# A change to a kernel

A Trainium2 kernel in raw Bass. Each change is traced through the code before it is run; then its result is given, and at the end why.

## The inputs

From the reference program:

~~~python
D_MODEL = 1024
BATCH = 1
SEQ = 512
DEPTH = 1
CHUNK = 64
Q_BLOCK = 128
A_HEADS = 8
A_HEAD_DIM = 64
A_WIDTH = A_HEADS * A_HEAD_DIM
B_HEADS = 8
B_Q_RANK = 256
B_KV_RANK = 128
B_NOPE = 64
B_ROPE = 32
B_V_DIM = 64
B_WIDTH = B_HEADS * B_V_DIM
ROPE_BASE = 10000.0
FFN_HIDDEN = 2816
NORM_EPS = 1e-6
NEG_INF = -1e30
IN_SIZES = (A_WIDTH, A_WIDTH, A_WIDTH, A_HEADS, B_Q_RANK, B_KV_RANK, B_ROPE, D_MODEL, D_MODEL)
IN_WIDTH = 3 * A_WIDTH + A_HEADS + B_Q_RANK + B_KV_RANK + B_ROPE + 2 * D_MODEL
NSA_HEADS = 16
NSA_KV_GROUPS = 2
NSA_HEADS_PER_GROUP = NSA_HEADS // NSA_KV_GROUPS
NSA_HEAD_DIM = 64
CMP_BLOCK = 32
CMP_STRIDE = 16
CMP_HIDDEN = 256
SLC_BLOCK = 64
SLC_TOPN = 16
WINDOW = 512
ROPE_THETA = 500000.0
ROPE_DIM = NSA_HEAD_DIM // 4
FORCED_SCORE = 1.0e4
RET_HEADS = 8
RET_KEY_DIM = 64
RET_VAL_DIM = 128
RET_CHUNK = 128
RET_ROPE_THETA = 10000.0
D_FF = 2816
EPS = 1e-6
GN_EPS = 1e-5
NEG_INF_2 = -1e30
NSA_Q_W = NSA_HEADS * NSA_HEAD_DIM
D_IN = sum(IN_WIDTHS)
def setup_inputs(seed=0):
    out = dict(first_inputs(seed))
    for name, value in second_inputs(seed + 1).items():
        if name != "x":
            out[name + "_2"] = value
    return out
def setup_inputs(seed=0):
    import zlib
    import numpy as np
    out = dict(_drawn_inputs(seed))
    spreads = {}
    factors = {'q_a_norm_g': 8.0,
     'kv_a_norm_g': 6.924,
     'b_gate': 8.0,
     'ffn1_norm_2': 5.867,
     'mix_norm_2': 4.389,
     'cmp_pos_emb_2': 52.201,
     'ret_gn_gain_2': 23.613,
     'ffn2_norm_2': 20.52,
     'final_norm_2': 22.416}
    for name, (base, spread) in spreads.items():
        noise = np.random.default_rng([zlib.crc32(name.encode()), seed]).standard_normal(out[name].shape)
        drawn = base * np.exp(spread * noise) if base else spread * noise
        out[name] = __import__('jax').numpy.asarray(drawn.astype(out[name].dtype))
    for name, factor in factors.items():
        out[name] = (out[name] * factor).astype(out[name].dtype)
    return out
~~~

## The kernel

This version passes the check below. Parts that the changes do not touch are left out, as marked.

~~~python
from contextlib import ExitStack
import numpy as np
import concourse.bass as bass
from concourse import mybir
P = 128
D = 1024
S = 512
KT = D // P
TB = S // P
FF = 2816
FT = FF // P
RING = 4
# ... lines 13 to 52 left out
def build_program(nc, stream, xt, cols, tables, rows, decays, pos, w2, out):
    top = ExitStack()
    with top:
# ... lines 56 to 133 left out
        def mm3(to, a_hi, a_lo, b_hi, b_lo, start=True, stop=True):
# ... lines 135 to 137 left out
        def mm2(to, both, first, second, start=True, stop=True):
            nc.tensor.matmul(to, both, first, start=start, stop=False, skip_group_check=True)
            return nc.tensor.matmul(to, both, second, start=False, stop=stop, skip_group_check=True)
        def tile_chunk(slot, to, b_hi, b_lo, at=0, tiles=KT, normed=None):
# ... lines 142 to 180 left out
        def joint_gains(dve):
# ... lines 182 to 186 left out
            nc.vector.tensor_scalar(weights, weights, EPS, None, ALU.add).then_inc(gains_made, 1)
# ... lines 188 to 191 left out
        ffn_sems = {k: sem(f"ffn_{k}") for k in ("scaled", "silu", "product", "hi", "lo", "x", "done")}
# ... lines 193 to 216 left out
        def feed_forward(name, factor, gain, source_done, banks_free, joint=None, closing=None, opened=None):
# ... lines 218 to 273 left out
            def pe_part(pe):
# ... lines 275 to 347 left out
                def down(j, k, start, stop, i=0, n=0):
                    pe.wait_ge(s["lo"], k + (b + 3))
                    slot = ready(pe, first_down, j, i, n)
                    for o in (range(KT) if stop else DOWN_ORDER):
# ... lines 352 to 358 left out
                        if stop and o < KT - 1:
                            last.then_inc(s["done"], 1)
# ... lines 361 to 377 left out
                for o in range(KT):
# ... lines 379 to 384 left out
                    if o < KT - 1:
                        end.then_inc(s["done"], 1)
# ... lines 387 to 544 left out
            def dve_part(dve):
# ... lines 546 to 552 left out
                for k in range(1, KT):
# ... lines 554 to 556 left out
                    nc.vector.tensor_tensor(total_sq, squares[:, 0, :] if k == 1 else total_sq, squares[:, k % 4, :],
                                            ALU.add).then_inc(m["added"], 1)
# ... lines 559 to 577 left out
                def joined(to, bank, n):
                    nc.vector.tensor_tensor(to, banks[bank][:, 0:H], snaps[:, n], ALU.add).then_inc(c["gated"], 1)
                def seven(i, q, more):
# ... lines 581 to 606 left out
                    if joint and q == 1 and more:
                        dve.wait_ge(f["square"], i + 1)
                        dve.wait_ge(f["added"], i + 1)
                        nc.vector.tensor_tensor(fin_r[:], banks[3][:], fin_r[:], ALU.add).then_inc(f["added"], 1)
# ... lines 611 to 650 left out
                for k in range(KT):
                    if k < KT - 1:
                        dve.wait_ge(s["done"], done_before + k + 1)
                    else:
                        finished(dve, first_down, FT - 1)
                    nc.vector.scalar_tensor_tensor(x[:, k, :], banks[k][:], factor, x[:, k, :],
                                                   ALU.mult, ALU.add).then_inc(s["x"], 1)
# ... lines 658 to 681 left out
            def squares_to(dve, k):
# ... lines 683 to 685 left out
                nc.vector.tensor_tensor(total_sq, squares[:, 0, :] if k == 1 else total_sq, squares[:, k % 4, :],
                                        ALU.add).then_inc(m["added"], 1)
            def pool_part(pool):
# ... lines 689 to 691 left out
                def sums(i, q):
                    pool.wait_ge(raw_in[q], 32 * i + (raw_loaded + 32))
                    a11, a12, a21, a22 = (raw_of(n, i, q) for n in (S2, S4, S3, S1))
                    nc.gpsimd.tensor_tensor(a22, a21, a22, ALU.add).then_inc(c["sum"], 1)
# ... lines 696 to 837 left out
        def attention(q_raw, k_raw, v_raw, y_tile, scale, latent, fg):
# ... lines 839 to 951 left out
            def joined(dve, h):
# ... lines 953 to 955 left out
                nc.vector.tensor_tensor(y1[r, to, :], y1[r, to, :], banks[6 + h % 2][r, :], ALU.add).then_inc(s["out"], 1)
# ... lines 957 to 981 left out
            def biased(dve, h):
                for place_of, qb in enumerate(SCORE_ORDER):
# ... lines 984 to 990 left out
                    nc.vector.tensor_tensor_reduce(prob[:, h % 2, scores_rows(qb)], score_bank(qb), bias, 1.0, -3.0e38,
                                                   ALU.add, ALU.max, top_s[:, n:n + 1]).then_inc(s["biased"], 1)
# ... lines 993 to 1040 left out
        def mixer1():
# ... lines 1042 to 1167 left out
            def act_part(act):
# ... lines 1169 to 1252 left out
                def between_b(act, h):
                    for k in ({4: (0, 1), 5: (2, 3), 6: (4, 5), 7: (6,)}.get(h, ())):
# ... lines 1255 to 1261 left out
            def dve_part(dve):
# ... lines 1263 to 1282 left out
                for j in range(8):
# ... lines 1284 to 1292 left out
                    if j == 3:
                        step(nc.vector.tensor_scalar(rope_c[r, :], rope_s[r, :], 1.0 / TWO_PI[3], MAGIC, ALU.mult, ALU.add))
                        step(nc.vector.tensor_scalar(rope_c[r, :], rope_c[r, :], MAGIC, None, ALU.subtract))
                    if 4 <= j < 7:
                        step(nc.vector.scalar_tensor_tensor(rope_s[r, :], rope_c[r, :], -TWO_PI[j - 4], rope_s[r, :],
                                                            ALU.mult, ALU.add))
                    if j == 7:
                        step(nc.vector.tensor_scalar(rope_s[r, :], rope_s[r, :], -PI_BELOW, PI_BELOW, ALU.max, ALU.min))
                for j in range(3):
# ... lines 1302 to 1307 left out
                    if j == 1:
                        step(nc.vector.tensor_scalar(rope_c[r, :], rope_c[r, :], -1.0, HALF_PI, ALU.mult, ALU.add))
# ... lines 1310 to 1317 left out
                nc.vector.tensor_scalar(forget[0:8, 0, :], forget[0:8, 0, :], col[0:8, COLS["bf"]:COLS["bf"] + 1], None,
                                        ALU.add).then_inc(a["f_dve"], 1)
# ... lines 1320 to 1336 left out
                step(nc.vector.tensor_tensor(y1[r, 7, :], y1[r, 7, :], rope_t[r, :], ALU.add))
# ... lines 1338 to 1379 left out
            def pool_part(pool):
                for k in range(1, KT):
# ... lines 1382 to 1384 left out
                    nc.gpsimd.tensor_tensor(total_sq, squares[:, 0, :] if k == 1 else total_sq, squares[:, k % 4, :],
                                            ALU.add).then_inc(m["added"], 1)
# ... lines 1387 to 1427 left out
                def between_b(pool, h):
                    for k in ({4: (0, 1), 5: (2, 3), 6: (4, 5), 7: (6,)}.get(h, ())):
# ... lines 1430 to 1474 left out
        def merge_one():
# ... lines 1476 to 1528 left out
            def dve_part(dve):
# ... lines 1530 to 1539 left out
                for j in range(KT):
                    ahead(low_part, dve, fo, j)
                    finished(dve, fo, j)
                    nc.vector.tensor_tensor(x[:, j, :], x[:, j, :], banks[j % 4][:], ALU.add).then_inc(s["x"], 1)
            def pool_part(pool):
# ... lines 1545 to 1549 left out
                for T in range(KT):
# ... lines 1551 to 1553 left out
                    nc.gpsimd.tensor_tensor(m1_temp(T, 0), m1_temp(T, 0), m1_temp(T, 1), ALU.add).then_inc(s["sum"], 1)
# ... lines 1555 to 1558 left out
        nsa_s = sb("nsa_s", [P, S], F32, A0 + 2 * K)
# ... lines 1560 to 1573 left out
        nqk = sb("nqk", [P, 12, S], F32, A0 + 32 * K)
        nv = sb("nv", [P, TB, 256], F32, A0 + 56 * K)
        swapped = sb("swapped", [P, 2, S], F32, A0 + 92 * K)
# ... lines 1577 to 1633 left out
        def mixer2(n_mix2, x_done, last_sum, recip_done, opened):
# ... lines 1635 to 1639 left out
            def tables_in(pool):
# ... lines 1641 to 1643 left out
                for tile in (nsa_c, nsa_s, ret_c, ret_s, cmp_c, cmp_s, cmp_add, cmp_keep):
# ... lines 1645 to 1689 left out
            q = {k: sem(f"b2_q_{k}") for k in ("swapped", "sines", "out", "done")}
# ... lines 1691 to 1772 left out
                        last = nc.tensor.matmul(banks[4 + kv][:, 0:256], both, w_lo[:, slot, w], start=False,
                                                stop=k == 15, skip_group_check=True)
                    last.then_inc(used, 1)
                kq_chunk(8)
                folded(1)
                nsa_first[0](pe)
                kq_chunk(9)
                compressed_v()
            def act_part(act):
                def gelus(kv):
                    act.wait_ge(t["pre"], kv + 1)
                    for half in range(2):
                        before = banks[6 + kv][:, 64 * half:64 * half + 64]
                        if kv == 0:
                            nc.scalar.activation(hidden_k[:, half, :], before, ACT.Gelu_apprx_tanh
                                                 ).then_inc(t["gelu"], 1)
                        else:
                            nc.scalar.activation(
                                hidden_v[:, half].rearrange("p g (f n) -> p g f n", f=4),
                                before.rearrange("p (g o n) -> p g o n", g=2, o=1).to_broadcast([P, 2, 4, 32]),
                                ACT.Gelu_apprx_tanh).then_inc(t["gelu"], 1)
                def blocks_high(kv):
                    act.wait_ge(t["blk"], 8 * (kv + 1))
                    nc.scalar.activation(blk_parts[:, kv, :, 0, :], blk[:, kv], ACT.Copy).then_inc(t["hi"], 1)
                ahead(high_part, act, fv, 1)
                blocks_high(0)
                ahead(high_part, act, fg, 0)
                finished(act, fg, 0)
                nc.scalar.activation(gate_fm[0:48, :], banks[3][0:48, :], ACT.Sigmoid).then_inc(t["gate"], 1)
                for c in range(8):
                    if c == 2:
                        blocks_high(1)
                    ahead(high_part, act, fm, 2 * c)
                    if c == 7:
                        act.wait_ge(t["kc"], 4)
                        high_kc(0)
                    ahead(high_part, act, fm, 2 * c + 1)
                    if c == 4:
                        gelus(0)
                    if c == 5:
                        act.wait_ge(t["lo"], 2)
                        act.wait_ge(q["done"], 5)
                        high_q(0)
                        act.wait_ge(k_twice, 64)
                        high_k(0)
                    if c == 6:
                        act.wait_ge(t["v"], 4)
                        high_v(0)
                    if c == 7:
                        cross_q(act, 0)
                ahead(high_part, act, fk, 0)
                gelus(1)
                nsa_first[1](act)
                ahead(high_part, act, fk, 1)
                act.wait_ge(t["kc"], 5)
                high_vc(0)
            def dve_part(dve):
                dve.sem_inc(q["out"], 4)
                dve.wait_ge(*ck_done)
                dve.wait_ge(consts_made, 3)
                ahead(low_part, dve, fv, 0)
                for to, part, emb in block_sums(0):
                    nc.vector.tensor_tensor(to, part, emb, ALU.add).then_inc(t["blk"], 1)
                ahead(low_part, dve, fv, 1)
                finished(dve, fv, 1)
                for tb in range(TB):
                    nc.vector.tensor_copy(nv[:, tb, :], banks[4 + tb][:, 0:256]).then_inc(t["v"], 1)
                ahead(low_part, dve, fg, 0)
                dve.wait_ge(t["tables"], 128)
                nc.vector.tensor_tensor(fold, ident[:, 0:64], ident[:, 64:P], ALU.add)
                for n in range(10):
                    if n == 9:
                        nsa_first[2](dve)
                    if n in (4, 8):
                        kv = n // 4 - 1
                        finished(dve, fm, 2 * n - 1)
                        nc.vector.tensor_copy(pre[:, kv, :], banks[4 + kv][:, 0:256]).then_inc(t["hid"], 1)
                    if n == 9:
                        nsa_first[3](dve)
                    for c in ((2 * n, 2 * n + 1) if n < 8 else (0,) if n == 8 else ()):
# ... lines 1853 to 1863 stand in the diff
                            last = nc.vector.tensor_tensor(nqk[r, 2 * n + 8 + g, :], bank[r, :], nsa_c[r, :], ALU.mult)
                        last.then_inc(q["out"], 1)
                    if n == 0:
                        dve.wait_ge(t["gate_t"], 1)
                        nc.vector.tensor_copy(gates[:], banks[6][:, 0:192].rearrange("p (t h) -> p t h", t=TB)
                                              ).then_inc(t["gates"], 1)
                    if n == 3:
                        centring(dve)
                    if n == 6:
                        dve.wait_ge(t["kv"], 1)
                        nc.vector.stream_shuffle(kc_sw[:], banks[6][:, 128:192], SWAP8).then_inc(t["kc"], 1)
                        nc.vector.tensor_tensor(kc_raw[:], banks[6][:, 128:192], cmp_c[:], ALU.mult).then_inc(t["kc"], 1)
                        dve.wait_ge(t["kc"], 1)
                        nc.vector.tensor_tensor(kc_sw[:], kc_sw[:], cmp_s[:], ALU.mult).then_inc(t["kc"], 1)
                        dve.wait_ge(t["kc"], 3)
                        nc.vector.tensor_tensor(kc_raw[:], kc_raw[:], kc_sw[:], ALU.add).then_inc(t["kc"], 1)
                ahead(low_part, dve, fk, 1)
                dve.wait_ge(t["kv"], 3)
                nc.vector.tensor_copy(vc_raw[:], banks[6][:, 192:448].rearrange("p (g d) -> p g d", g=2)
                                      ).then_inc(t["kc"], 1)
            def pool_part(pool):
                def blocks_low(kv):
                    pool.wait_ge(t["hi"], kv + 1)
                    nc.gpsimd.tensor_tensor(blk_parts[:, kv, :, 1, :], blk[:, kv], blk_parts[:, kv, :, 0, :],
                                            ALU.subtract).then_inc(t["lo"], 1)
                blocks_low(0)
                pool.wait_ge(*ck_done)
                for n, (to, part, emb) in enumerate(block_sums(1)):
                    pool.wait_ge(t["blk"], 8 + n)
                    nc.gpsimd.tensor_tensor(to, part, emb, ALU.add).then_inc(t["blk"], 1)
                pool.wait_ge(t["blk"], 16)
# ... lines 1895 to 1909 stand in the diff
                                                    ALU.add).then_inc(q["done"], 1)
                        for g in range(2):
                            r, other, tile = slice(64 * g, 64 * g + 64), slice(64 - 64 * g, P - 64 * g), 2 * n + 8 + g
                            pool.wait_ge(q["done"], 2 * n + g + 1)
                            pool.dma_start(nqk[other, tile, :], nqk[r, tile, :]).then_inc(k_twice, 16)
                    if n == 2:
                        nc.gpsimd.memset(cpad[:], 0.0).then_inc(t["pad"], 1)
                    if n == 5:
                        low_q(pool, 0)
                        low_k(pool, 0, 0)
                    if n == 6:
                        low_kc(pool, 0, 4)
                    if n == 7:
                        finished(pool, fm, 7)
                        low_v(pool, 0)
                low_vc(pool, 0)
            prepare = (act_part, pe_part, dve_part, pool_part)
            return [cmp, prepare, nsa_out[:4]], nsa_out[4]
        def sparse_attention(start):
            s = {k: sem(f"nsa_{k}") for k in ("k_hi", "k_lo", "v_hi", "v_lo", "q_hi", "q_lo", "q_done", "guard",
                                              "c_dve", "c_exp", "c_turned", "c_hi", "c_lo", "zero",
                                              "cleared", "r_swapped", "r_sines", "r_done", "rv_turned", "rv_hi", "rv_lo")}
            s.update({k: att_sems[k] for k in ("scored", "biased", "negated", "exp", "inverse", "scaled", "turned", "hi", "lo",
                                               "summed", "half", "out")})
            z = atts
            fn = FIRST["b2_nsa"]
            UNITS = 32
            units = [(0, 0), (0, 1), (1, 0), (1, 1)]
            def summed_by(unit):
                return 18 * (unit // 4) + (5, 9, 14, 18)[unit % 4]
            lower, upper = slice(0, 64), slice(64, P)
            def k_ready(g, part):
                return 6 if g == 0 else {"kc": 8, 0: 10, 1: 12}[part]
            t, q, k_twice = start
            first_act, first_pool, first_pe, retain = retention(s)
            NORDER = range(TB)
            AT_C = (banks[0][:, 0:NC], banks[0][:, NC + P:2 * NC + P], banks[1][:, 0:NC], banks[1][:, NC + 3 * P:2 * NC + 3 * P])
            def keys(tile, m, r=slice(0, P), width=S):
                return tile[r, NC + m * S:NC + m * S + width]
            def rows_bank(qb):
                return (banks[0][:, NC:NC + P], banks[0][:, 2 * NC + P:2 * NC + 3 * P], banks[1][:, NC:NC + 3 * P],
                        banks[2][:])[qb]
            def rows_with_windows(qb):
                return (banks[0][:, 0:NC + P], banks[0][:, NC + P:2 * NC + 3 * P], banks[1][:, 0:NC + 3 * P])[qb]
            def score(pe, U):
                j, m = units[U % 4]
                if U % 16 < 2:
                    pe.wait_ge(s["k_lo"], k_ready(U // 16, m))
                if U % 4 == 0:
                    pe.wait_ge(s["q_done"], 2 * (U // 4 + 1))
                for n, qb in enumerate(NORDER):
                    at_least(pe, s["biased"], 4 * (U - 1) + max(n, 1) + 1, z["biased"])
                    at, width = slice(qb * P, (qb + 1) * P), (qb + 1) * P
                    if m == 0 and qb < TB - 1:
                        last = mm2(rows_with_windows(qb), nq[:, j, at], nk_a[:, 0:NC + width], nk_b[:, 0:NC + width])
                    else:
                        last = mm2(rows_bank(qb), nq[:, j, at], keys(nk_a, m, width=width), keys(nk_b, m, width=width))
                    if m == 0 and qb == TB - 2:
                        last = mm2(AT_C[TB - 1], nq[:, j, (TB - 1) * P:S], kc_a, kc_b)
                    last.then_inc(s["scored"], 1)
            def first_scores(pe):
                pe.wait_ge(q["out"], 12)
                score(pe, 0)
            def pe_part(pe):
                pe.wait_ge(s["zero"], 1)
                def turn(U, kb):
                    at_least(pe, s["lo"], 4 * U + kb - 1, z["lo"])
                    for qb in range(kb, TB):
                        if kb == 0:
                            pe.wait_ge(s["scaled"], 4 * U + qb + 1 + z["scaled"])
                        last = nc.tensor.transpose(banks[4 + kb % 2][:, (qb - kb) * P:(qb - kb + 1) * P],
                                                   nprob[:, U % 2, OFF[qb] + kb * P:OFF[qb] + (kb + 1) * P], ident[:])
                    last.then_inc(s["turned"], 1)
                def values(U, kb):
                    m = units[U % 4][1]
                    pe.wait_ge(s["lo"], 4 * U + kb + 1 + z["lo"])
                    at = slice(KOFF[kb], KOFF[kb + 1])
                    mm2(banks[6][:, kb * P:S], nvs[:, kb, m, :], npt_hi[:, at], npt_lo[:, at], False,
                        m == 1 and kb == TB - 1).then_inc(s["summed"], 1)
                def compressed_turn(i, j):
# ... lines 1990 to 2043 left out
            def high_k(g, sets=(0, 1)):
                for m in sets:
                    k = nqk[:, g + 8 + 2 * m, :]
# ... lines 2047 to 2058 left out
            def high_q(i):
                for j in range(2):
                    r = halves(j)[0]
                    nc.scalar.activation(nq[r, j, :], nqk[r, i, :], ACT.Copy).then_inc(s["q_hi"], 1)
# ... lines 2063 to 2067 left out
            def low_q(pool, i):
# ... lines 2069 to 2071 left out
                for j in range(2):
                    r = halves(j)[0]
                    pool.wait_ge(s["q_hi"], 2 * i + j + 1)
                    nc.gpsimd.tensor_tensor(q_low[r, :], nqk[r, i, :], nq[r, j, :], ALU.subtract).then_inc(s["q_lo"], 1)
                    pool.wait_ge(s["q_lo"], 2 * i + j + 1)
            def low_k(pool, g, base, sets=(0, 1)):
                for m in sets:
                    k = nqk[:, g + 8 + 2 * m, :]
# ... lines 2080 to 2112 left out
            def act_part(act):
# ... lines 2114 to 2157 left out
                act.wait_ge(q["done"], 12)
# ... lines 2159 to 2210 left out
            def compressed_sums(dve, i, j):
                dve.wait_ge(s["scored"], 4 * (4 * i + 2 * j) + 3 + z["scored"])
                near = banks[0][:, 0:2 * (NC + P)].rearrange("p (t w) -> p t w", w=NC + P)[:, :, 0:NC]
                step(dve, i, j, nc.vector.tensor_tensor(csc[:, j, 0:2], near, cmp_add[:, 0:2], ALU.add), 1, False)
                for qb in (2, 3):
                    step(dve, i, j, nc.vector.tensor_tensor(csc[:, j, qb], AT_C[qb], cmp_add[:, qb], ALU.add), qb, qb == 3)
# ... lines 2217 to 2219 left out
            def biased(dve, U):
                for place_of, qb in enumerate(NORDER):
# ... lines 2222 to 2227 left out
                    nc.vector.tensor_tensor_reduce(nprob[:, U % 2, scores_rows(qb)], rows_bank(qb),
                                                   bias_tri[:, S - width:S], 1.0, -3.0e38, ALU.add, ALU.max,
# ... lines 2230 to 2256 left out
            def dve_part(dve):
# ... lines 2258 to 2264 left out
                def joined(i, j):
# ... lines 2266 to 2268 left out
                    nc.vector.tensor_tensor(a_raw[r, i, :], a_raw[r, i, :], banks[6][r, :], ALU.add).then_inc(s["out"], 1)
# ... lines 2270 to 2276 left out
                def compressed_scale(i, j):
# ... lines 2278 to 2280 left out
                    step(dve, i, j, nc.vector.tensor_reduce(total_c, csc[:, j], AX.X, ALU.add), 7)
# ... lines 2282 to 2323 left out
            def pool_part(pool):
                pool.wait_ge(q["done"], 12)
                for i in range(8):
# ... lines 2327 to 2338 left out
                    nc.gpsimd.tensor_tensor(r_qk[:, i, :], r_qk[:, i, :], r_swap[:], ALU.add).then_inc(s["r_done"], 1)
# ... lines 2340 to 2346 left out
        def retention(nsa):
            s = {k: sem(f"ret_{k}") for k in ("staged_hi", "staged_lo", "scored", "weighted", "hi", "lo", "summed",
                                              "out", "square", "var", "root", "recip", "done", "gated", "cleared")}
# ... lines 2350 to 2430 left out
            def act_part(act):
# ... lines 2432 to 2437 left out
                def rooted(h):
                    act.wait_ge(s["var"], h + 1)
                    at_least(act, s["done"], h)
# ... lines 2441 to 2459 left out
                for h in range(HEADS):
# ... lines 2461 to 2475 left out
                    for k in A_TILES.get(h, ()):
# ... lines 2477 to 2494 left out
            def dve_part(dve, joined):
# ... lines 2496 to 2505 left out
                def normalise(h):
# ... lines 2507 to 2511 left out
                    nc.vector.scalar_tensor_tensor(r_raw[:, h, :], r_raw[:, h, :], col[:, at:at + 1], gn_r[:], ALU.mult,
                                                   ALU.mult).then_inc(s["done"], 1)
                    dve.wait_ge(gr_in, 16)
                    dve.wait_ge(s["done"], h + 1)
# ... lines 2516 to 2532 left out
            def pool_part(pool):
# ... lines 2534 to 2539 left out
                for h in range(HEADS):
# ... lines 2541 to 2546 left out
                    for k in A_TILES.get(h, ()):
# ... lines 2548 to 2570 left out
        def merge_two(ret, r_low):
# ... lines 2572 to 2619 left out
            def dve_part(dve):
# ... lines 2621 to 2631 left out
                for j in range(KT):
                    ahead(low_part, dve, fo, j)
                    finished(dve, fo, j)
                    nc.vector.tensor_tensor(x[:, j, :], x[:, j, :], banks[j % 4][:], ALU.add).then_inc(s["x"], 1)
            def pool_part(pool):
# ... lines 2637 to 2648 left out
                for T in range(KT):
# ... lines 2650 to 2652 left out
                    nc.gpsimd.tensor_tensor(m2_temps[:, T, 0, :], m2_temps[:, T, 0, :], m2_temps[:, T, 1, :],
                                            ALU.add).then_inc(s["sum"], 1)
# ... lines 2655 to 2834 left out
~~~

## The check

Each version is built for the chip and then run in the instruction-level simulator with its race detector on. The run must end, and the outputs must be finite and agree with the reference within bounds. A version can fail by a data race, a semaphore race, a deadlock, NaN or inf, wrong values, a read of memory that it has not written, or a refusal by the build. The simulator fills memory that was never written with NaN and refuses most reads of bytes that still belong to an earlier tile.

## Change 1, to the kernel above

~~~diff
--- before.py
+++ after.py
@@ -1853,11 +1853,20 @@
                         ahead(low_part, dve, fm if n < 8 else fk, c)
                     finished(dve, *place_of(n))
                     if n >= 2:
-                        dve.wait_ge(q["done"], {2: 2, 3: 4}.get(n, n + 1))
+                        dve.wait_ge(q["done"], 2 if n == 2 else n + 2)
                     bank = bank_of(n)
                     nc.vector.stream_shuffle(swapped[:, n % 2, :], bank[:], SWAP8).then_inc(q["swapped"], 1)
                     if n >= 2:
                         nc.vector.tensor_tensor(nqk[:, n - 2, :], bank[:], nsa_c[:], ALU.mult).then_inc(q["out"], 1)
+                        if n == 2:
+                            dve.wait_ge(q["done"], 4)
+                        dve.wait_ge(q["swapped"], n + 1)
+                        nc.vector.tensor_tensor(swapped[:, n % 2, :], swapped[:, n % 2, :], nsa_s[:],
+                                                ALU.mult).then_inc(q["sines"], 1)
+                        dve.wait_ge(q["out"], n + 5)
+                        dve.wait_ge(q["sines"], n + 1)
+                        nc.vector.tensor_tensor(nqk[:, n - 2, :], nqk[:, n - 2, :], swapped[:, n % 2, :],
+                                                ALU.add).then_inc(q["done"], 1)
                     else:
                         for g in range(2):
                             r = slice(64 * g, 64 * g + 64)
@@ -1895,15 +1904,12 @@
                 for n in range(10):
                     if n == 2:
                         blocks_low(1)
-                    pool.wait_ge(q["swapped"], n + 1)
-                    nc.gpsimd.tensor_tensor(swapped[:, n % 2, :], swapped[:, n % 2, :], nsa_s[:],
-                                            ALU.mult).then_inc(q["sines"], 1)
-                    pool.wait_ge(q["out"], n + 5)
-                    pool.wait_ge(q["sines"], n + 1)
-                    if n >= 2:
-                        nc.gpsimd.tensor_tensor(nqk[:, n - 2, :], nqk[:, n - 2, :], swapped[:, n % 2, :],
-                                                ALU.add).then_inc(q["done"], 1)
-                    else:
+                    if n < 2:
+                        pool.wait_ge(q["swapped"], n + 1)
+                        nc.gpsimd.tensor_tensor(swapped[:, n % 2, :], swapped[:, n % 2, :], nsa_s[:],
+                                                ALU.mult).then_inc(q["sines"], 1)
+                        pool.wait_ge(q["out"], n + 5)
+                        pool.wait_ge(q["sines"], n + 1)
                         for g in range(2):
                             r, tile = slice(64 * g, 64 * g + 64), 2 * n + 8 + g
                             nc.gpsimd.tensor_tensor(nqk[r, tile, :], nqk[r, tile, :], swapped[r, n % 2, :],
~~~

### Trace

1. Diff, hunk by hunk.
 - Hunk 1, DVE: the wait on `q["done"]` before the shuffle becomes 2 for n=2 and n+2 for n>=3 (it was 2, 4, then n+1).
 - Hunk 1, DVE, n>=2: new in-place product `swapped[:, n % 2, :]` by `nsa_s`, incrementing `q["sines"]`; new add into `nqk[:, n - 2, :]`, incrementing `q["done"]`; new waits `done >= 4` (n=2 only), `swapped >= n + 1`, `out >= n + 5`, `sines >= n + 1`.
 - Hunk 2, Pool: the product and its four waits run only for n<2; the add for n>=2 is gone. The two half adds and the `k_twice` DMAs stay. No bank, shape or allocation changes.

2. Counts before the change. `dve.sem_inc(q["out"], 4)` gives 4, and each n adds one, so after n `out` is n+5. `swapped` and `sines` are n+1 after n. `done` gains 2 at n=0 and 2 at n=1, then 1 each: 2, 4, 5, 6, ..., 12. Slot n%2 needs trip n-2 finished: n=2 needs 2, n=3 needs 4, n=4 needs 5, which matches the old table.

3. First trips. n=0 and n=1 run as before: DVE shuffles and multiplies the two halves into tiles 8 to 11, and Pool waits `swapped >= n + 1`, multiplies, waits `out >= 5` or 6, and adds twice. At n=2 DVE waits `done >= 2`, so both Pool adds that read slot 0 have completed before the shuffle overwrites it. The multiply makes `out` 7. `dve.wait_ge(q["done"], 4)` follows, then `swapped >= 3`, the product makes `sines` 3, `out >= 7` and `sines >= 3` hold, and the add makes `done` 5. Reads of slot 0 and `nqk[:, 0]` both follow completion waits on their writers. The same-engine hazard that the Trainium skill's VectorE page describes, a DVE read after a DVE write with no semaphore, is therefore covered.

4. Middle trip n=3, slot 1. The wait is 5, which includes Pool's four adds and DVE's n=2 add, so Pool has finished with slot 1. `swapped` goes to 4, `out` to 8, `sines` to 4, `done` to 6. At n=4 the wait is 6 and slot 0's last reader was the n=2 add at 5. Last trip n=9: wait 11, reached at n=8; `out` 14, `sines` 10, `done` 12. Totals equal the old ones, so `act.wait_ge(q["done"], 12)` and `pool.wait_ge(q["done"], 12)` are still met.

5. Can two engines' increments meet one wait on `q["done"]`? Pool waits for 1, 2, 3 and 4 before its DMAs. DVE's first increment comes after `wait_ge(q["done"], 4)`, when all four Pool increments have landed. DVE's wait for 2 sees only Pool increments. ACT's wait for 5 before `high_q(0)` needs the single DVE increment of n=2, after the four of Pool. The n=2 wait closes this.

6. The same question for `q["sines"]`. Pool increments it twice and waits for 1 and 2; its adds follow those waits. DVE's third increment follows `done >= 4`, hence both Pool increments and both Pool waits. `swapped` and `out` are still incremented by DVE alone in the printed lines.

7. Does DVE read `nsa_s` too early? Table loading lists `nsa_s` among eight tiles, and `dve.wait_ge(t["tables"], 128)` stands before the loop: 8 times 16. That covers the new operand. Operands are F32 in SBUF over all 128 partitions, both starting at partition 0, so the quadrant hang of the VectorE page does not arise; that page gives `tensor_tensor` two read ports, so the form is legal.

8. Deadlock. DVE's only remaining cross-engine waits here are `done >= 2` and `done >= 4`. Pool reaches those adds after `blocks_low(0)`, the block sums and DVE trips 0 and 1, all before DVE stops at n=2. `blocks_low(1)` stands after Pool's n=1 adds, and ACT's `high_q(0)` needs `done` 5, whose fifth increment DVE now supplies. At n=9 `nsa_first[2]` and `nsa_first[3]` may need Pool's low parts; Pool no longer waits on `swapped`, `out` and `sines` for DVE's trips 2 to 9, so the graph loses these edges. Every wait inserted on DVE for its own counts is satisfied by an instruction issued earlier there.

9. Removed Pool waits: for n=2 to 9, `swapped >= n + 1`, `out >= n + 5` and `sines >= n + 1`. Pool can now run ahead. `low_q(pool, 0)` reads `nqk[r, 0, :]`, now written by DVE. Its printed wait `s["q_hi"]` follows ACT's `high_q(0)`, which follows `done >= 5`; the chain DVE, ACT, Pool orders the read. Later `low_q` calls in Pool's part follow `done >= 12`.

10. `low_k(pool, 0, 0)` reads tiles 8 and 10. Their adds are Pool's own, and their copied halves arrive by DMA; ACT waits for `k_twice` 64 before `high_k(0)`. The waits inside `low_k` are left out. `low_kc` is preceded on ACT by `t["kc"] >= 4`, from DVE n=6; its body is left out. `low_v` still has `finished(pool, fm, 7)`.

11. Does `memset(cpad[:], 0.0)` now land on bytes that someone still uses? It used to follow DVE's n=2 shuffle and multiply. It now follows Pool's n=1 adds and `blocks_low(1)`, which waits `t["hi"] >= 2` from ACT at c=2. The placement of `cpad` and `q_low` is left out, so an overlay that relied on the removed waits can be neither shown nor excluded.

12. Are the PSUM readers changed? DVE still reads each bank in the shuffle and the multiply, and `out` is incremented on the multiply, as before. `first_scores` waits `out >= 12`, the multiply of n=7. The new product and add touch SBUF only, so no bank is held longer.

13. Weighing. The new DVE chain is ordered at every slot and count, the totals match, and the arithmetic is the same product and sum on fp32. The riskiest new access is DVE's overwrite and reuse of `swapped` and its joining of `done` after Pool; `dve.wait_ge(q["done"], 4)` and the n+2 wait close it. What remains is the earlier Pool writes to unseen placements, a possible data race and not a shown one. The forecast is that the version will pass.

Verdict before the run: it passes the check (chance of passing: 77 in 100).

### Result

The version passed the check.

## Why change 1 passed

A near version failed with a semaphore race:

~~~text
SemaphoreRace: DVE (I-15528) increments semaphore 211:b2_q_sines from 2 to 3 and is not ordered after Pool (I-18605)'s wait for it >= 2, which can be met by Pool (I-18602) (incremented it to 2) and also by this update: on hardware the wait may pass after either.
~~~

From that version to this one:

~~~diff
--- before.py
+++ after.py
@@ -1859,4 +1859,6 @@
                     if n >= 2:
                         nc.vector.tensor_tensor(nqk[:, n - 2, :], bank[:], nsa_c[:], ALU.mult).then_inc(q["out"], 1)
+                        if n == 2:
+                            dve.wait_ge(q["done"], 4)
                         dve.wait_ge(q["swapped"], n + 1)
                         nc.vector.tensor_tensor(swapped[:, n % 2, :], swapped[:, n % 2, :], nsa_s[:],
~~~

The change lets two engines increment `q["sines"]` and `q["done"]`. The place most likely to break is the n=1 to n=2 hand-over. Pool's second product takes `sines` from 1 to 2. Pool then waits `pool.wait_ge(q["sines"], n + 1)`, that is 2, before the adds that read slot 1 of `swapped`. DVE's first product at n=2 takes `sines` from 2 to 3.

In the near version DVE reached that product after `done >= 2`, which proves only Pool's n=0 adds. Its increment could therefore count towards Pool's wait for 2 before Pool's own product had finished. The message names exactly this: Pool's wait `>= 2`, which Pool's increment or DVE's 2 to 3 could meet. With another order Pool's adds could read an unfinished slot.

The two added lines, `if n == 2:` and `dve.wait_ge(q["done"], 4)`, order it. `done` reaches 4 only after Pool's n=1 adds, which Pool issues after its `sines >= 2` wait. The same wait keeps DVE's first `done` increment behind all four of Pool's. The message shows a breach of the rule: an increment that a wait does not count, but that can also meet the wait, must be ordered after that wait or after the increments which the wait counts. In the printed lines of the original kernel Pool alone incremented both semaphores.

On a chip. No chip run of this version is shown, and a pass in the simulator leaves that open.

The trace in hindsight. The forecast was right. Step 6 decided it: "DVE's third increment follows `done >= 4`, hence both Pool increments and both Pool waits", the very ordering the near version lacked. For `done`, step 5 shows that Pool's four increments come before DVE's first.

Step 8 is false in "DVE's only remaining cross-engine waits here are `done >= 2` and `done >= 4`": the same loop also prints waits on `t["gate_t"]` (1) and `t["kv"]` (1), besides `finished` and `ahead`. Those stood before the change, so the conclusion survives. Step 1 miscounts in "the product and its four waits": the diff shows three Pool waits there, on `swapped`, `out` and `sines`, as step 9 lists; nothing rests on the number.

The counts recompute: `out` 14, `sines` 10, `done` 12 after n=9. Steps 10 and 11 rested on left-out bodies and placements; the pass settles the early Pool writes for the simulator only.

To carry over. When part of a loop moves to another engine that increments the same semaphores, check at the hand-over that the new engine's first increment of each one is ordered after the old engine's last wait on it, as for `sines` here, or after every increment which that wait counts, as for `done`, not just after its earlier work.
